# A change to a kernel

A Trainium2 kernel in Tile for eight cores. Each change is traced through the code before it is run; then its result is given, and at the end why.

## The inputs

From the reference program:

~~~python
D_MODEL = 1024
BATCH = 1
SEQ = 1024
DEPTH = 1
SSM_WIDTH = D_MODEL // 4
SSM_GROUP = 16
SSM_GROUPS = SSM_WIDTH // SSM_GROUP
SSM_STATE = 64
RET_HEAD_DIM = 64
RET_WIDTH = D_MODEL // 4
RET_HEADS = RET_WIDTH // RET_HEAD_DIM
RET_CHUNK = 128
ATT_HEAD_DIM = 64
ATT_WIDTH = D_MODEL // 2
ATT_HEADS = ATT_WIDTH // ATT_HEAD_DIM
DILATED_BRANCHES = ((128, 1), (512, 4), (2048, 16))
ATT_BLOCK = 128
MIX_WIDTH = SSM_WIDTH + RET_WIDTH + ATT_WIDTH
IN_WIDTH = SSM_WIDTH + 4 * RET_WIDTH + 3 * ATT_WIDTH
D_FF = 4 * D_MODEL
DEEPNORM_ALPHA = (2 * DEPTH) ** 0.25
DEEPNORM_BETA = (8 * DEPTH) ** -0.25
LN_EPS = 1e-5
DT_MIN = 1e-3
DT_MAX = 1e-1
kernel_name = "hymba_s5_retnet_longnet_deepnorm"
_first_inputs = setup_float32
_narrow_inputs = setup_float32
~~~

The reference program's inputs, by name, type and shape, before any split over the cores:

~~~text
x: bfloat16 [1, 1024, 1024]
w_in: bfloat16 [1, 1024, 2816]
ssm_lambda_re: bfloat16 [1, 16, 64]
ssm_lambda_im: bfloat16 [1, 16, 64]
ssm_b_re: bfloat16 [1, 16, 64, 16]
ssm_b_im: bfloat16 [1, 16, 64, 16]
ssm_c_re: bfloat16 [1, 16, 16, 64]
ssm_c_im: bfloat16 [1, 16, 16, 64]
ssm_d: bfloat16 [1, 256]
ssm_log_dt: bfloat16 [1, 16]
ssm_w_glu: bfloat16 [1, 256, 256]
ssm_b_glu: bfloat16 [1, 256]
ssm_out_norm: bfloat16 [1, 256]
ret_out_norm: bfloat16 [1, 256]
attn_out_norm: bfloat16 [1, 512]
w_out: bfloat16 [1, 1024, 1024]
ln1_w: bfloat16 [1, 1024]
ln1_b: bfloat16 [1, 1024]
mlp_w1: bfloat16 [1, 1024, 4096]
mlp_w2: bfloat16 [1, 4096, 1024]
ln2_w: bfloat16 [1, 1024]
ln2_b: bfloat16 [1, 1024]
~~~

## The kernel

This version passes the check below.

~~~python
import math
import ml_dtypes
import numpy as np
import concourse.bass as bass
from concourse import mybir
bf = mybir.dt.bfloat16
f32 = mybir.dt.float32
AF = mybir.ActivationFunctionType
OP = mybir.AluOpType
AX = mybir.AxisListType
GROUPS = [list(range(8))]
ALPHA = 2.0 ** 0.25
EPS = 1e-5
NEG = -1e30
NW2A = 8
TWO_PI = 2.0 * math.pi
MAGIC = 1.5 * 2.0 ** 23
def input_shard_spec():
    return {}
def _consts():
    i = np.arange(128)
    cols = {}
    eye = np.eye(128)
    q, k = i[:, None], i[None, :]
    prev = np.where(128 + q - k <= 128, -(128.0 + q - k), NEG)
    diag = np.where(q >= k, -(q - k).astype(float), NEG)
    par = np.where((q >= k) & (q % 2 == k % 2), -8.0 * (q - k), NEG)
    cols["eye"] = eye
    cols["att"] = np.concatenate([prev, diag, par], axis=1)
    x = np.arange(240)
    cols["w1h"] = (x[None, :] == (i // 8 + 112)[:, None]).astype(float)
    x = np.arange(192)
    cols["w2h"] = (x[None, :] == (i // 2 + 64)[:, None]).astype(float)
    x = np.arange(136)
    cols["zh"] = (x[None, :] == (8 * (i % 16) + 7)[:, None]).astype(float)
    x = np.arange(130)
    cols["zh2"] = (x[None, :] == (2 * (i % 64) + 1)[:, None]).astype(float)
    cols["m8"] = (np.arange(8)[None, :] == (i % 8)[:, None]).astype(float)
    cols["m2"] = (np.arange(2)[None, :] == (i % 2)[:, None]).astype(float)
    cols["n8"] = (np.arange(8)[None, :] == (i // 16)[:, None]).astype(float)
    cols["n2"] = (np.arange(2)[None, :] == (i // 64)[:, None]).astype(float)
    cols["blk"] = ((i[:, None] // 32) == (i[None, :] // 32)).astype(float) / 64.0
    cols["blk4"] = ((i[:, None] // 32) == np.arange(4)[None, :]).astype(float) / 64.0
    cols["ones"] = np.ones((128, 2))
    cols["rep"] = (i[:, None] == (i[None, :] % 32)).astype(float)
    cols["cmask"] = ((i[:, None] // 16) == np.arange(2)[None, :]).astype(float)
    off, o = {}, 0
    for n, a in cols.items():
        off[n] = (o, a.shape[1])
        o += a.shape[1]
    cb = np.concatenate(list(cols.values()), axis=1).astype(ml_dtypes.bfloat16)
    fc = {}
    fc["rdiff"] = np.where(k >= q, (k - q).astype(float), 1e6)
    fc["xi"] = np.broadcast_to(i[None, :] + 1.0, (128, 128))
    fc["zeta"] = (127.0 - i)[:, None]
    fc["j"] = np.broadcast_to(np.r_[np.arange(9.0), np.arange(7.0, -1.0, -1.0)][None, :], (128, 17))
    fc["mq"] = np.where(i < 64, 0.125, 0.0)[:, None]
    fc["mr"] = np.where(i < 64, 0.0, 0.125)[:, None]
    fc["c"] = np.broadcast_to(np.arange(128.0)[None, :], (128, 128))
    foff, o = {}, 0
    for n, a in fc.items():
        foff[n] = (o, a.shape[1])
        o += a.shape[1]
    cf = np.concatenate(list(fc.values()), axis=1).astype(np.float32)
    per = np.zeros((8, 4), np.float32)
    for p in range(8):
        lg = np.log(np.float32(1.0) - np.float32(2.0) ** np.float32(-5.0 - p // 2))
        per[p] = [lg, 2.0 ** -(p + 1.0), np.exp(np.float32(128.0) * lg), 4.0 * 2.0 ** -(p + 1.0)]
    return cb, off, cf, foff, per
def kernel(tc, ins, outs):
    nc = tc.nc
    V, S, P, T = nc.vector, nc.scalar, nc.gpsimd, nc.tensor
    out = outs[0]
    cb_np, cbo, cf_np, cfo, per_np = _consts()
    cb_d = nc.inline_tensor(cb_np, name="cb_tab")
    cf_d = nc.inline_tensor(cf_np, name="cf_tab")
    per_d = nc.inline_tensor(per_np, name="per_tab")
    from contextlib import ExitStack
    ET = mybir.EngineType
    with ExitStack() as es:
        cp = es.enter_context(tc.sbuf_pool(name="keep", bufs=1))
        early_cm = tc.sbuf_pool(name="early", bufs=1)
        ep_ = early_cm.__enter__()
        pp = es.enter_context(tc.psum_pool(name="ps", bufs=1))
        es.enter_context(tc.manual_schedule(engines={ET.PE, ET.DVE, ET.Activation}))
        def keep(shape, dt, name):
            return cp.tile(shape, dt, name=name)
        def early(shape, dt, name, tag=None, bufs=1):
            return ep_.tile(shape, dt, tag=tag or name, bufs=bufs, name=name)
        def psum(shape, dt=f32, tag="B"):
            return pp.tile(shape, dt, tag="ps" + tag, bufs={"A": 3, "B": 2}.get(tag, 1), name="ps")
        x = ins["x"][0]
        w_in = ins["w_in"][0].rearrange("(k p) c -> p k c", p=128)
        pid_a = nc.scalar.partition_id()
        pid_g = nc.gpsimd.partition_id()
        pid_s = nc.sync.partition_id()
        cb = keep([128, cb_np.shape[1]], bf, "cb")
        nc.sync.dma_start(out=cb[:, 0:128], in_=cb_d[:, 0:128])
        def C(n, a=0, b=None):
            o, w = cbo[n]
            return cb[:, o + a:o + (w if b is None else b)]
        xin = []
        for b in range(4):
            t = early([128, 2, 1024], bf, "xin", bufs=4)
            nc.sync.dma_start(out=t[:], in_=x[256 * b:256 * b + 256, :].rearrange("(b p) f -> p b f", p=128))
            xin += [t[:, 0, :], t[:, 1, :]]
        wz = early([128, 8, 384], bf, "wz")
        half = pid_a // 2
        lam = early([128, 2], bf, "lam")
        ldt = early([128, 1], bf, "ldt")
        cf = early([128, cf_np.shape[1]], f32, "cf")
        for g in range(2):
            nc.scalar.dma_start(out=ldt[64 * g:64 * g + 64, :], in_=ins["ssm_log_dt"][0:1, bass.ds(pid_a * 2 + g, 1)].to_broadcast([64, 1]))
        nc.scalar.dma_start(out=lam[:, 0:1], in_=ins["ssm_lambda_re"][0].rearrange("g n -> (g n)")[bass.ds(pid_a * 128, 128)].rearrange("(p o) -> p o", o=1))
        nc.scalar.dma_start(out=lam[:, 1:2], in_=ins["ssm_lambda_im"][0].rearrange("g n -> (g n)")[bass.ds(pid_a * 128, 128)].rearrange("(p o) -> p o", o=1))
        nc.scalar.dma_start(out=cf[:], in_=cf_d[:, :])
        for j in range(3):
            nc.scalar.dma_start(out=wz[:, :, 128 * j:128 * j + 64], in_=w_in[:, :, bass.ds(pid_a * 64 + 1280 + 512 * j, 64)])
            if j < 2:
                nc.scalar.dma_start(out=wz[:, :, 128 * j + 64:128 * j + 128], in_=w_in[:, :, bass.ds(half * 64 + 256 + 256 * j, 64)])
        nc.gpsimd.dma_start(out=wz[:, :, 320:352], in_=w_in[:, :, bass.ds(pid_g * 32 + 768, 32)])
        nc.gpsimd.dma_start(out=wz[:, :, 352:384], in_=w_in[:, :, bass.ds(pid_g * 32, 32)])
        per = keep([128, 4], f32, "per")
        nc.gpsimd.dma_start(out=per[:], in_=per_d[bass.ds(pid_g, 1), :].to_broadcast([128, 4]))
        braw = early([128, 2, 16], bf, "braw")
        craw = early([32, 2, 64], bf, "craw")
        dsk = early([32, 1], bf, "dsk")
        for ri, (bn, cn) in enumerate((("ssm_b_re", "ssm_c_re"), ("ssm_b_im", "ssm_c_im"))):
            nc.gpsimd.dma_start(out=braw[:, ri, :], in_=ins[bn][0, bass.ds(pid_g * 2, 2)].rearrange("g p h -> (g p) h"))
            nc.gpsimd.dma_start(out=craw[:, ri, :], in_=ins[cn][0, bass.ds(pid_g * 2, 2)].rearrange("g h p -> (g h) p"))
        nc.gpsimd.dma_start(out=dsk[:], in_=ins["ssm_d"][0, bass.ds(pid_g * 32, 32)].rearrange("(p o) -> p o", o=1))
        def F(n, a=0, b=None):
            o, w = cfo[n]
            return cf[:, o + a:o + (w if b is None else b)]
        bbd = early([128, 2, 32], bf, "bbd")
        V.memset(bbd[:], 0.0)
        cnat = early([32, 2, 2, 64], bf, "cnat")
        nc.sync.dma_start(out=cb[:, 128:], in_=cb_d[:, 128:])
        xo = keep([128, 1024], bf, "xo")
        nc.sync.dma_start(out=xo[:], in_=x[bass.ds(pid_s * 128, 128), :])
        wrg = keep([128, 8, 256], bf, "wrg")
        nc.sync.dma_start(out=wrg[:], in_=w_in[:, :, 1024:1280])
        wglu = keep([128, 2, 256], bf, "wglu")
        bglu = keep([128, 2], bf, "bglu")
        nc.sync.dma_start(out=wglu[:], in_=ins["ssm_w_glu"][0].rearrange("(q s) c -> q s c", s=2))
        nc.sync.dma_start(out=bglu[:], in_=ins["ssm_b_glu"][0].rearrange("(q s) -> q s", s=2))
        nwb = keep([128, 8], bf, "nwb")
        for nm_, a, n in (("attn_out_norm", 0, 4), ("ret_out_norm", 4, 2), ("ssm_out_norm", 6, 2)):
            nc.sync.dma_start(out=nwb[:, a:a + n], in_=ins[nm_][0].rearrange("(q s) -> q s", s=n))
        ln1 = keep([128, 2, 8], bf, "ln1")
        nc.sync.dma_start(out=ln1[:, 0, :], in_=ins["ln1_w"][0].rearrange("(k p) -> p k", p=128))
        nc.sync.dma_start(out=ln1[:, 1, :], in_=ins["ln1_b"][0].rearrange("(k p) -> p k", p=128))
        bulk = []
        def big(dst, src):
            d_ = nc.sync.dma_start(out=dst, in_=src)
            if len(bulk) >= 2:
                tc.add_manual_dep(d_.ins, bulk[-2].ins.name, mybir.DependencyInfo(mybir.DependencyClass.Sync, mybir.DependencyReason.DATA),
                                  reason="two bulk loads in flight")
            bulk.append(d_)
        wo = cp.tile([128, 8, 1024], bf, tag="wo", name="wo")
        w_out = ins["w_out"][0]
        big(wo[:, 4:6, :], w_out[256:512, :].rearrange("(q s) c -> q s c", s=2))
        big(wo[:, 6:8, :], w_out[0:256, :].rearrange("(q s) c -> q s c", s=2))
        big(wo[:, 0:4, :], w_out[512:1024, :].rearrange("(q s) c -> q s c", s=4))
        w1 = keep([128, 8, 4096], bf, "w1")
        w1d = ins["mlp_w1"][0].rearrange("(k p) c -> p k c", p=128)
        for j in range(8):
            big(w1[:, :, 512 * j:512 * j + 512], w1d[:, :, 512 * j:512 * j + 512])
        w2a = keep([128, NW2A, 1024], bf, "w2a")
        w2d = ins["mlp_w2"][0].rearrange("(f p) c -> p f c", p=128)
        for j in range(NW2A // 4):
            big(w2a[:, 4 * j:4 * j + 4, :], w2d[:, 4 * j:4 * j + 4, :])
        send = keep([128, 8, 128], bf, "send")
        sflat = send[:].rearrange("p r t -> p (r t)")
        xT = early([128, 8, 1024], bf, "xT")
        z = [early([128, 1024], bf, "z%d" % c) for c in range(3)]
        zr = early([128, 1024], bf, "zr")
        def do_x(b, on_act):
            tp = psum([128, 8, 128], bf)
            for k in range(8):
                T.transpose(tp[:, k, :], xin[b][:, 128 * k:128 * k + 128], C("eye"))
            (S.copy if on_act else V.tensor_copy)(xT[:, :, 128 * b:128 * b + 128], tp[:])
        def do_z(hb, c, on_act):
            zp = psum([128, 512], tag="po%d" % (1 + c % 2) if hb else "A")
            for k in range(8):
                T.matmul(zp[:], lhsT=wz[:, k, 128 * c:128 * c + 128], rhs=xT[:, k, 512 * hb:512 * hb + 512],
                         start=k == 0, stop=k == 7)
            dst = z[c][:, 512 * hb:512 * hb + 512]
            if c == 0:
                V.tensor_scalar(dst, zp[:], F("mq"), None, OP.mult)
                S.activation(zr[:, 512 * hb:512 * hb + 512], zp[:], AF.Identity, scale=F("mr"))
            elif on_act:
                S.copy(dst, zp[:])
            else:
                V.tensor_copy(dst, zp[:])
        lamf = early([128, 2], f32, "lamf")
        dt = early([128, 1], f32, "dt")
        lt = early([128, 2], f32, "lt")
        th = early([128, 1], f32, "th")
        ang = early([128, 2, 17], f32, "ang")
        trg = early([128, 2, 17], f32, "trg")
        phi = early([128, 1], f32, "phi")
        cang = early([128, 2, 128], f32, "cang")
        rot = early([128, 3, 128], f32, "rot")
        mag = early([128, 17], f32, "mag")
        dmat = early([128, 128], bf, "dmat")
        xi = early([128, 128], bf, "xi")
        zeta = early([128, 1], f32, "zeta")
        abias = early([128, 640], bf, "abias")
        apw = early([128, 2, 17], f32, "apw")
        rho = early([128, 2, 128], f32, "rho")
        fr = early([128, 8], f32, "fr")
        bb = early([128, 2, 32], f32, "bb")
        t32 = early([128, 2, 32], f32, "t32")
        bbb = early([128, 2, 32], bf, "bbb")
        cc = early([128, 2, 32], f32, "cc")
        G = early([128, 2, 12, 32], bf, "G")
        gt = early([128, 4, 9, 32], f32, "gt")
        et = early([128, 2, 8, 32], bf, "et")
        E = early([128, 4, 128], bf, "E")
        tm = early([128, 256], bf, "tm")
        dskf = early([128, 1], f32, "dskf")
        def reduce_angle(dst, src, shape, n):
            k_ = early(shape, f32, "ang" + n)
            V.tensor_scalar(k_[:], src, 1.0 / TWO_PI, MAGIC, OP.mult, OP.add)
            V.tensor_scalar(k_[:], k_[:], MAGIC, None, OP.subtract)
            c1 = 6.28125
            c2 = float(np.float32(TWO_PI - c1))
            V.scalar_tensor_tensor(dst, k_[:], -c1, src, OP.mult, OP.add)
            V.scalar_tensor_tensor(dst, k_[:], -c2, dst, OP.mult, OP.add)
            V.tensor_scalar(dst, dst, 3.141592, -3.141592, OP.min, OP.max)
        def tables_dt():
            S.activation(dt[:], ldt[:], AF.Exp)
            V.tensor_copy(lamf[:], lam[:])
            V.tensor_scalar(lt[:], lamf[:], dt[:], None, OP.mult)
            S.activation(mag[:], F("j"), AF.Exp, scale=lt[:, 0:1])
        def tables_ret():
            S.activation(dmat[:], F("rdiff"), AF.Exp, scale=per[:, 0:1])
            S.activation(xi[:], F("xi"), AF.Exp, scale=per[:, 0:1])
            S.activation(zeta[:], F("zeta"), AF.Exp, scale=per[:, 0:1])
        def tables_angle():
            reduce_angle(th[:], lt[:, 1:2], [128, 1], "a")
            V.tensor_scalar(ang[:, 1, :], F("j"), th[:], None, OP.mult)
            V.tensor_scalar(ang[:, 0, :], F("j"), th[:], math.pi / 2, OP.mult, OP.add)
            reduce_angle(trg[:], ang[:], [128, 2, 17], "b")
            V.tensor_copy(phi[:], trg[:, 1, 8:9])
            V.tensor_scalar(cang[:, 0, :], F("c"), phi[:], math.pi / 2, OP.mult, OP.add)
            V.tensor_scalar(cang[:, 1, :], F("c"), phi[:], None, OP.mult)
            reduce_angle(cang[:], cang[:], [128, 2, 128], "c")
            S.activation(trg[:], trg[:], AF.Sin)
            S.activation(rot[:, 0:2, :], cang[:], AF.Sin)
        def att_tables():
            V.tensor_scalar(abias[:, 0:256], C("att", 0, 256), per[:, 1:2], None, OP.mult)
            V.tensor_scalar(abias[:, 256:512], C("att", 0, 256), per[:, 3:4], None, OP.mult)
            V.tensor_scalar(abias[:, 512:640], C("att", 256, 384), per[:, 1:2], None, OP.mult)
        def tables_small():
            P.tensor_scalar(rot[:, 2, :], rot[:, 1, :], -1.0, None, OP.mult)
            V.tensor_tensor(apw[:], trg[:], mag[:].unsqueeze(1).to_broadcast([128, 2, 17]), OP.mult)
            P.memset(rho[:], 0.0)
            P.tensor_scalar(rho[:], rho[:], mag[:, 8:9], None, OP.add)
            P.memset(rho[:, 1, 0:1], 0.0)
            V.tensor_scalar(fr[:, 0:1], apw[:, 0, 1:2], -1.0, None, OP.add)
            V.tensor_tensor(fr[:, 1:2], lamf[:, 0:1], lamf[:, 0:1], OP.mult)
            V.scalar_tensor_tensor(fr[:, 1:2], lamf[:, 1:2], lamf[:, 1:2], fr[:, 1:2], OP.mult, OP.add)
            V.reciprocal(fr[:, 2:3], fr[:, 1:2])
            V.tensor_tensor(fr[:, 3:4], apw[:, 1, 1:2], lamf[:, 1:2], OP.mult)
            V.scalar_tensor_tensor(fr[:, 3:4], fr[:, 0:1], lamf[:, 0:1], fr[:, 3:4], OP.mult, OP.add)
            V.tensor_tensor(fr[:, 4:5], fr[:, 3:4], fr[:, 2:3], OP.mult)
            V.tensor_tensor(fr[:, 5:6], fr[:, 0:1], lamf[:, 1:2], OP.mult)
            V.scalar_tensor_tensor(fr[:, 5:6], apw[:, 1, 1:2], lamf[:, 0:1], fr[:, 5:6], OP.mult, OP.subtract)
            V.tensor_tensor(fr[:, 6:7], fr[:, 5:6], fr[:, 2:3], OP.mult)
            for g in range(2):
                V.tensor_copy(bbd[64 * g:64 * g + 64, :, 16 * g:16 * g + 16], braw[64 * g:64 * g + 64])
            V.tensor_scalar(t32[:, 0, :], bbd[:, 1, :], fr[:, 6:7], None, OP.mult)
            V.tensor_scalar(t32[:, 1, :], bbd[:, 0, :], fr[:, 6:7], None, OP.mult)
            V.scalar_tensor_tensor(bb[:, 0, :], bbd[:, 0, :], fr[:, 4:5], t32[:, 0, :], OP.mult, OP.subtract)
            V.scalar_tensor_tensor(bb[:, 1, :], bbd[:, 1, :], fr[:, 4:5], t32[:, 1, :], OP.mult, OP.add)
            V.tensor_copy(bbb[:], bb[:])
        def tables_c():
            V.tensor_tensor(cnat[:], craw[:].unsqueeze(2).to_broadcast([32, 2, 2, 64]),
                            C("cmask")[0:32].unsqueeze(1).unsqueeze(3).to_broadcast([32, 2, 2, 64]), OP.mult)
            cps = psum([128, 2, 32], bf)
            for ri in range(2):
                T.transpose(cps[:, ri, :], cnat[:, ri].rearrange("p g n -> p (g n)"), C("eye", 0, 32)[0:32, :])
            V.tensor_copy(cc[:], cps[:])
            dps = psum([128, 2])
            T.matmul(dps[:, 0:1], lhsT=C("rep")[0:32], rhs=dsk[:], start=True, stop=True)
            V.tensor_copy(dskf[:], dps[:, 0:1])
        def tables_big():
            def bj(a, n):
                return a.unsqueeze(2).to_broadcast([128, n, 32])
            def bc(a, n):
                return a.unsqueeze(1).to_broadcast([128, n, 32])
            gt2 = early([128, 4, 8, 32], f32, "gt2", tag="xin", bufs=4)
            P.memset(G[:, :, 0:3, :], 0.0)
            ar, ai = apw[:, 0, 9:17], apw[:, 1, 9:17]
            P.tensor_tensor(gt2[:, 0], bj(ar, 8), bc(bb[:, 0, :], 8), OP.mult)
            P.tensor_tensor(gt2[:, 1], bj(ai, 8), bc(bb[:, 1, :], 8), OP.mult)
            P.tensor_tensor(gt2[:, 2], bj(ar, 8), bc(bb[:, 1, :], 8), OP.mult)
            P.tensor_tensor(gt2[:, 3], bj(ai, 8), bc(bb[:, 0, :], 8), OP.mult)
            P.tensor_tensor(et[:, 0], gt2[:, 0], gt2[:, 1], OP.subtract)
            P.tensor_tensor(et[:, 1], gt2[:, 2], gt2[:, 3], OP.add)
            ar, ai = apw[:, 0, 0:9], apw[:, 1, 0:9]
            V.tensor_tensor(gt[:, 0], bj(ar, 9), bc(cc[:, 0, :], 9), OP.mult)
            V.tensor_tensor(gt[:, 1], bj(ai, 9), bc(cc[:, 1, :], 9), OP.mult)
            V.tensor_tensor(gt[:, 2], bj(ar, 9), bc(cc[:, 1, :], 9), OP.mult)
            V.tensor_tensor(gt[:, 3], bj(ai, 9), bc(cc[:, 0, :], 9), OP.mult)
            V.tensor_tensor(G[:, 0, 3:12, :], gt[:, 0], gt[:, 1], OP.subtract)
            V.scalar_tensor_tensor(G[:, 1, 3:12, :], gt[:, 2], -1.0, gt[:, 3], OP.mult, OP.subtract)
        def tables_pe():
            tps = psum([128, 256])
            for tau in range(4):
                for ri in range(2):
                    T.matmul(tps[32 * tau:32 * tau + 32, :], lhsT=bbb[:, ri, :],
                             rhs=G[:, ri, 3 - tau:11 - tau, :].rearrange("p j c -> p (j c)"),
                             start=ri == 0, stop=ri == 1, tile_position=(0, 32 * tau))
            V.tensor_copy(tm[:], tps[:])
            eps_ps = psum([128, 4, 128], bf)
            for ri in range(2):
                for h in range(2):
                    T.transpose(eps_ps[:, 2 * ri + h, :], et[:, ri, 4 * h:4 * h + 4, :].rearrange("p t c -> p (t c)"), C("eye"))
            V.tensor_copy(E[:], eps_ps[:])
        v1 = early([128, 8, 96], bf, "v1")
        v2 = early([128, 8, 64], bf, "v2")
        v3 = early([128, 8, 64], bf, "v3")
        kz = early([128, 8, 128], bf, "kz")
        zc = z[2]
        def do_v1(h):
            vp = psum([128, 4, 128], bf)
            for i_ in range(4):
                n = 4 * h + i_
                T.transpose(vp[:, i_, :], zc[:, 128 * n:128 * n + 128], C("eye"))
            V.tensor_copy(v1[:, 4 * h:4 * h + 4], vp[:, :, 0:96])
        def do_v2(h):
            zc2 = zc[:].rearrange("p (n i r) -> p n r i", n=2, r=4)
            vp = psum([128, 4, 128], bf)
            for r in range(4):
                T.transpose(vp[:, r, :], zc2[:, h, r, :], C("eye"))
            S.copy(v2[:, 4 * h:4 * h + 4], vp[:, :, 0:64])
        def do_v3():
            zc3 = zc[:].rearrange("p (i r) -> p r i", r=8)
            vp = psum([128, 8, 128], bf)
            for r in range(8):
                T.transpose(vp[:, r, :], zc3[:, r, :], C("eye"))
            S.copy(v3[:], vp[:, :, 0:64])
        u = early([128, 2, 128], bf, "u")
        r1 = early([128, 2, 128], f32, "r1")
        r2 = early([128, 2, 128], f32, "r2")
        ws = early([128, 2, 128], f32, "ws")
        sp = early([128, 2, 128], bf, "sp")
        y = early([128, 256], f32, "y")
        y2 = early([128, 256], f32, "y2")
        ge = early([128, 256], bf, "ge")
        def tab(i0):
            return rot[:, i0, :].unsqueeze(1).to_broadcast([128, 2, 128])
        def ssm_u():
            up = psum([128, 2, 128])
            zu = zc[96:128, :].rearrange("p (c h t) -> p h t c", h=2, t=4)
            for tau in range(4):
                for h in range(2):
                    T.matmul(up[32 * tau:32 * tau + 32, h, :], lhsT=C("eye", 96, 128)[96:128, :], rhs=zu[:, h, tau, :],
                             start=True, stop=True, tile_position=(96, 32 * tau))
            V.tensor_copy(u[:], up[:])
        def ssm_e():
            ep = psum([128, 2, 128])
            for ri in range(2):
                for h in range(2):
                    T.matmul(ep[:, ri, :], lhsT=E[:, 2 * ri + h, :], rhs=u[:, h, :], start=h == 0, stop=h == 1)
            V.tensor_tensor(r1[:], ep[:], tab(0), OP.mult)
            V.tensor_tensor(r2[:, 0, :], ep[:, 1, :], rot[:, 1, :], OP.mult)
            V.tensor_tensor(r2[:, 1, :], ep[:, 0, :], rot[:, 2, :], OP.mult)
            P.tensor_tensor(r1[:], r1[:], r2[:], OP.add)
        def ssm_scan():
            V.tensor_tensor_scan(ws[:].rearrange("p a b -> p (a b)"), rho[:].rearrange("p a b -> p (a b)"),
                                 r1[:].rearrange("p a b -> p (a b)"), 0.0, OP.mult, OP.add)
            P.tensor_tensor(r1[:], ws[:], tab(0), OP.mult)
            P.tensor_tensor(r2[:, 0, :], ws[:, 1, :], rot[:, 2, :], OP.mult)
            P.tensor_tensor(r2[:, 1, :], ws[:, 0, :], rot[:, 1, :], OP.mult)
            P.memset(sp[:, :, 0:1], 0.0)
            P.tensor_tensor(sp[:, :, 1:128], r1[:, :, 0:127], r2[:, :, 0:127], OP.add)
        def ssm_y():
            yp = psum([128, 2, 128])
            for h in range(2):
                T.matmul(yp[:, h, :], lhsT=tm[:, 128 * h:128 * h + 128], rhs=u[:, 0, :], start=True, stop=False)
                if h == 1:
                    T.matmul(yp[:, h, :], lhsT=tm[:, 0:128], rhs=u[:, 1, :], start=False, stop=False)
                for ri in range(2):
                    T.matmul(yp[:, h, :], lhsT=G[:, ri, 4 + 4 * h:8 + 4 * h, :].rearrange("p j c -> p (j c)"), rhs=sp[:, ri, :],
                             start=False, stop=ri == 1)
            V.scalar_tensor_tensor(y[:], u[:].rearrange("p a b -> p (a b)"), dskf[:], yp[:].rearrange("p a b -> p (a b)"), OP.mult, OP.add)
            P.tensor_tensor(y2[:], y[:], y[:], OP.mult)
            P.tensor_scalar(y2[:], y2[:], 0.044715, 1.0, OP.mult, OP.add)
            P.tensor_tensor(y2[:], y2[:], y[:], OP.mult)
        def ssm_out():
            S.activation(y2[:], y2[:], AF.Tanh, scale=0.7978845608028654)
            sv = sflat[96:128, :].rearrange("p (c h t) -> p h t c", h=2, t=4)
            V.scalar_tensor_tensor(ge[:], y2[:], 1.0, y[:], OP.add, OP.mult)
            for tau in range(4):
                src = ge[32 * tau:32 * tau + 32, :].rearrange("p (h c) -> p h c", h=2)
                if tau % 2:
                    S.activation(sv[:, :, tau, :], src, AF.Copy, scale=0.5)
                else:
                    V.tensor_scalar(sv[:, :, tau, :], src, 0.5, None, OP.mult)
        pass
        rqx = early([128, 8, 128], bf, "rqx", tag="wz")
        sds = []
        rsb = early([128, 8, 96], bf, "rsb")
        gtab = early([128, 32, 7], f32, "gtab")
        def ret_tables():
            P.memset(rsb[:], 0.0)
            P.memset(gtab[:], 0.0)
            P.tensor_scalar(gtab[:], gtab[:], per[:, 2:3], None, OP.add)
            P.memset(gtab[:, :, 0:1], 0.0)
        def ret_kz():
            vp = psum([128, 8, 128], bf)
            for n in range(8):
                T.transpose(vp[:, n, :], z[1][:, 128 * n:128 * n + 128], C("eye"))
            V.tensor_scalar(kz[:], vp[:], zeta[:], None, OP.mult)
            P.tensor_tensor(rqx[:], zr[:].rearrange("p (n q) -> p n q", n=8),
                            xi[:].unsqueeze(1).to_broadcast([128, 8, 128]), OP.mult)
        def ret_kv():
            kvp = psum([128, 32, 7])
            for n in range(7):
                T.matmul(kvp[:, :, n], lhsT=kz[:, n, :], rhs=v1[:, n, 64:96], start=True, stop=True)
            rst = early([128, 32, 7], f32, "rst")
            V.tensor_tensor_scan(rst[64:128].rearrange("p a b -> p (a b)"), gtab[64:128].rearrange("p a b -> p (a b)"),
                                 kvp[64:128].rearrange("p a b -> p (a b)"), 0.0, OP.mult, OP.add)
            P.tensor_copy(rsb[64:128, 1:8, 64:96], rst[64:128].rearrange("p e n -> p n e"))
        def ret_s(hb):
            if not sds:
                sds.append(early([128, 8, 128], bf, "sd", tag="xin", bufs=4))
            sd = sds[0]
            sp_ = psum([128, 4, 128])
            for n in range(4 * hb, 4 * hb + 4):
                T.matmul(sp_[:, n - 4 * hb, :], lhsT=z[1][:, 128 * n:128 * n + 128], rhs=zr[:, 128 * n:128 * n + 128],
                         start=True, stop=True)
            V.tensor_tensor(sd[:, 4 * hb:4 * hb + 4, :], sp_[:], dmat[:].unsqueeze(1).to_broadcast([128, 4, 128]), OP.mult)
        def ret_o(hb):
            op_ = psum([128, 4, 128])
            for n in range(4 * hb, 4 * hb + 4):
                T.matmul(op_[0:96, n - 4 * hb, :], lhsT=v1[:, n, :], rhs=sds[0][:, n, :], start=True, stop=n == 0)
                if n:
                    T.matmul(op_[0:96, n - 4 * hb, :], lhsT=rsb[:, n, :], rhs=rqx[:, n, :], start=False, stop=True)
            S.copy(sflat[64:96, 512 * hb:512 * hb + 512], op_[64:96].rearrange("p n q -> p (n q)"))
        q, k = z[0][:], z[1][:]
        q2 = q.rearrange("p (n i r) -> p n r i", n=2, r=4)
        k2 = k.rearrange("p (i r) -> p r i", r=4)
        q3 = q.rearrange("p (i r) -> p r i", r=8)
        k3 = k.rearrange("p (i r) -> p r i", r=8)
        blocks = {}
        for n in range(8):
            lo = 128 * max(n - 1, 0)
            blocks[n] = (q[:, 128 * n:128 * n + 128], k[:, lo:128 * n + 128], (0, 256) if n else (128, 256),
                         [v1[:, m, 0:64] for m in ((n - 1, n) if n else (n,))])
        for n in range(2):
            for r in range(4):
                blocks[8 + 4 * n + r] = (q2[:, n, r, :], k2[:, r, 0:128 * (n + 1)], (256, 512) if n else (384, 512),
                                         [v2[:, 4 * m + r, :] for m in ((0, 1) if n else (0,))])
        for c in range(8):
            blocks[16 + c] = (q3[:, c, :], k3[:, c, :], (512, 640), [v3[:, c, :]])
        gl = [[0], [1, 2], [3], [8, 9, 10, 11], [16, 17, 18, 19], [20, 21, 22, 23], [12, 13], [14, 15], [4, 5], [6, 7]]
        mb = early([128, 24], bf, "mb")
        nm = early([128, 24], f32, "nm")
        lsum = early([128, 24], f32, "lsum")
        po = [psum([128, 8, 64], tag="po0")]
        X1 = early([128, 2, 8, 8], bf, "X1")
        X2 = early([128, 2, 2, 2, 4], bf, "X2")
        hm = early([128, 3, 8], f32, "hm")
        hM = early([128, 8], f32, "hM")
        he = early([128, 3, 8], f32, "he")
        hl = early([128, 3, 8], f32, "hl")
        hw = early([128, 3, 8], f32, "hw")
        hb2 = early([128, 8], bf, "hb2")
        P.memset(hw[:], 0.0)
        Y1 = early([128, 8, 8], bf, "Y1")
        osc = early([128, 3, 8, 64], bf, "osc")
        P.memset(osc[:, 2], 0.0)
        def hub(si, src, h):
            V.tensor_tensor(X1[:, si, 4 * h:4 * h + 4], src[:, 4 * h:4 * h + 4].unsqueeze(2).to_broadcast([128, 4, 8]),
                            C("m8").unsqueeze(1).to_broadcast([128, 4, 8]), OP.mult)
            V.tensor_tensor(X2[:, si, h], src[:, 8 + 4 * h:12 + 4 * h].unsqueeze(1).to_broadcast([128, 2, 4]),
                            C("m2").unsqueeze(2).to_broadcast([128, 2, 4]), OP.mult)
            hp = psum([128, 2, 8])
            for i_ in range(4):
                n = 4 * h + i_
                T.matmul(hp[:, 0], lhsT=C("w1h", 112 - 16 * n, 240 - 16 * n), rhs=X1[:, si, n], start=i_ == 0, stop=False)
            T.matmul(hp[:, 1], lhsT=C("w2h", 64 - 64 * h, 192 - 64 * h), rhs=X2[:, si, h].rearrange("p b r -> p (b r)"),
                     start=False, stop=True)
            return hp
        def merge_max(h):
            r = slice(64 * h, 64 * h + 64)
            hp = hub(0, mb, h)
            V.tensor_copy(hm[r, 0:2], hp[r])
            V.tensor_copy(hm[r, 2], mb[r, 16:24])
            V.tensor_tensor(hM[r], hm[r, 0], hm[r, 1], OP.max)
            V.tensor_tensor(hM[r], hM[r], hm[r, 2], OP.max)
            V.tensor_tensor(he[r], hm[r], hM[r].unsqueeze(1).to_broadcast([64, 3, 8]), OP.subtract)
            S.activation(he[r], he[r], AF.Exp)
        wbs = {}
        def merge_a(h):
            r = slice(64 * h, 64 * h + 64)
            V.tensor_tensor(hl[r, 2], lsum[r, 16:24], he[r, 2], OP.mult)
            hp = hub(1, lsum, h)
            V.tensor_tensor(hl[r, 0:2], hp[r], he[r, 0:2], OP.mult)
            V.tensor_tensor(hl[r, 0], hl[r, 0], hl[r, 1], OP.add)
            V.tensor_tensor(hl[r, 0], hl[r, 0], hl[r, 2], OP.add)
            V.reciprocal(hl[r, 1], hl[r, 0])
            V.tensor_tensor(hw[r], he[r], hl[r, 1].unsqueeze(1).to_broadcast([64, 3, 8]), OP.mult)
            V.tensor_tensor(Y1[:, :, 4 * h:4 * h + 4], hw[:, 0].unsqueeze(2).to_broadcast([128, 8, 4]),
                            C("n8", 4 * h, 4 * h + 4).unsqueeze(1).to_broadcast([128, 8, 4]), OP.mult)
            V.tensor_tensor(hb2[:], hw[:, 1], C("n2", h, h + 1).to_broadcast([128, 8]), OP.mult)
            bp = psum([128, 2, 4])
            for c in range(8):
                T.matmul(bp[:, 0], lhsT=C("zh", 7 - c, 135 - c), rhs=Y1[:, c, 4 * h:4 * h + 4], start=c == 0, stop=False)
            for b in range(2):
                T.matmul(bp[:, 1], lhsT=C("zh2", 1 - b, 129 - b), rhs=hb2[:, 4 * b:4 * b + 4], start=False, stop=b == 1)
            wb = early([128, 2, 4], f32, "wb%d" % h)
            V.tensor_copy(wb[:], bp[:])
            wbs[h] = wb
        def merge_b(h):
            r = slice(64 * h, 64 * h + 64)
            wb = wbs[h]
            hs = slice(4 * h, 4 * h + 4)
            V.tensor_tensor(osc[r, 2], po[2][r], hw[r, 2].unsqueeze(2).to_broadcast([64, 8, 64]), OP.mult)
            for br in range(2):
                V.tensor_tensor(osc[:, br, hs], po[br][:, hs], wb[:, br].unsqueeze(2).to_broadcast([128, 4, 64]), OP.mult)
            mp = psum([128, 512], tag="A")
            m3 = mp[0:64, :].rearrange("p (i r) -> p r i", r=8)
            for c in range(8):
                T.matmul(m3[:, c, :], lhsT=osc[:, 2, c, :], rhs=C("eye", 64 * h, 64 * h + 64), start=c == 0, stop=False)
            for i_ in range(4):
                T.matmul(mp[0:64, 128 * i_:128 * i_ + 128], lhsT=osc[:, 0, 4 * h + i_, :], rhs=C("eye"), start=False, stop=False)
            m2 = mp[0:64, :].rearrange("p (i r) -> p r i", r=4)
            for i_ in range(4):
                T.matmul(m2[:, i_, :], lhsT=osc[:, 1, 4 * h + i_, :], rhs=C("eye"), start=False, stop=i_ == 3)
            S.copy(sflat[0:64, 512 * h:512 * h + 512], mp[0:64, :])
        def scores(gi):
            g = gl[gi]
            w = blocks[g[0]][2][1] - blocks[g[0]][2][0]
            nb = len(g)
            sps = psum([128, nb, w], tag="A")
            for i_, b in enumerate(g):
                qa, ka, (b0, b1), vs = blocks[b]
                T.matmul(sps[:, i_, :], lhsT=qa, rhs=ka, start=True, stop=False)
                T.matmul(sps[:, i_, :], lhsT=C("eye"), rhs=abias[:, b0:b1], start=False, stop=True)
            cs = slice(g[0], g[0] + nb)
            V.tensor_reduce(mb[:, cs], sps[:], AX.X, OP.max)
            V.tensor_scalar(nm[:, cs], mb[:, cs], -1.0, None, OP.mult)
            pr = early([128, nb, w], bf, "pr", bufs=3)
            for i_, b in enumerate(g):
                S.activation(pr[:, i_, :], sps[:, i_, :], AF.Exp, bias=nm[:, b:b + 1], accum_out=lsum[:, b:b + 1])
            return pr, nb * w // 128
        def ptrans(st_):
            pr, ns = st_
            ptp = psum([128, ns, 128], bf, tag="A")
            prf = pr[:].rearrange("p a (b c) -> p (a b) c", c=128)
            for s_ in range(ns):
                T.transpose(ptp[:, s_, :], prf[:, s_, :], C("eye"))
            pt = early([128, ns, 128], bf, "pt", bufs=3)
            V.tensor_copy(pt[:], ptp[:])
            return pt
        def pvmm(gi, pt):
            s_ = 0
            for b in gl[gi]:
                vs = blocks[b][3]
                for vi, va in enumerate(vs):
                    T.matmul(po[b // 8][:, b % 8, :], lhsT=pt[:, s_, :], rhs=va, start=vi == 0, stop=vi == len(vs) - 1)
                    s_ += 1
        xoT = keep([128, 8, 128], bf, "xoT")
        gate = keep([128, 2, 128], f32, "gate")
        nwf = keep([128, 8], f32, "nwf")
        mh = keep([128, 4], f32, "mh")
        bgf = keep([128, 2], f32, "bgf")
        wrgv = wrg[:].rearrange("p k (q s) -> p k s q", s=2)
        def do_gate():
            tp = psum([128, 8, 128], bf)
            for k_ in range(8):
                T.transpose(tp[:, k_, :], xo[:, 128 * k_:128 * k_ + 128], C("eye"))
            S.copy(xoT[:], tp[:])
            gp = psum([128, 2, 128])
            for s in range(2):
                for k_ in range(8):
                    T.matmul(gp[:, s, :], lhsT=wrgv[:, k_, s], rhs=xoT[:, k_, :], start=k_ == 0, stop=k_ == 7)
            S.activation(gate[:], gp[:], AF.Tanh, scale=0.5)
            V.scalar_tensor_tensor(gate[:], gate[:], 1.0, gp[:], OP.add, OP.mult)
        def own_consts():
            P.tensor_copy(nwf[:, 0:4], nwb[:, 0:4])
            P.tensor_scalar(nwf[:, 4:8], nwb[:, 4:8], 0.5, None, OP.mult)
            P.memset(mh[:], -0.5)
            P.tensor_scalar(bgf[:], bglu[:], 0.5, None, OP.mult)
        SC, PT = {}, {}
        def sc(g):
            SC[g] = scores(g)
        def tr(g):
            PT[g] = ptrans(SC[g])
        def pv(g):
            pvmm(g, PT[g])
        rb = keep([128, 4, 128], bf, "rb")
        ab = keep([128, 4, 128], bf, "ab")
        do_x(0, 0)
        do_x(1, 0)
        tables_dt()
        do_x(2, 0)
        do_x(3, 1)
        tables_angle()
        do_z(0, 0, 1)
        do_z(0, 1, 1)
        do_x(4, 0)
        do_z(0, 2, 1)
        do_x(5, 0)
        do_x(6, 1)
        do_x(7, 0)
        tables_ret()
        att_tables()
        do_v1(0)
        do_v2(0)
        sc(0)
        sc(1)
        own_consts()
        ret_tables()
        do_z(1, 0, 0)
        tr(0)
        sc(2)
        pv(0)
        tables_small()
        do_z(1, 1, 1)
        tr(1)
        sc(3)
        pv(1)
        tables_c()
        do_z(1, 2, 0)
        po.extend(psum([128, 8, 64], tag="po%d" % i_) for i_ in (1, 2))
        tr(2)
        do_v3()
        sc(4)
        pv(2)
        tr(3)
        sc(5)
        pv(3)
        tables_big()
        ssm_u()
        do_v1(1)
        do_v2(1)
        ret_kz()
        do_gate()
        tr(4)
        sc(6)
        pv(4)
        tables_pe()
        ret_s(0)
        tr(5)
        sc(7)
        pv(5)
        ssm_e()
        ret_kv()
        merge_max(0)
        tr(6)
        sc(8)
        pv(6)
        ssm_scan()
        ret_s(1)
        ret_o(0)
        tr(7)
        sc(9)
        pv(7)
        merge_a(0)
        ssm_y()
        ret_o(1)
        merge_b(0)
        tr(8)
        merge_max(1)
        pv(8)
        ssm_out()
        with tc.collective(replica_groups=GROUPS, shared_outs=[rb[:], ab[:]], sems=2) as ccol:
            ra, rc = ccol.sems
            inc = 0
            for a in range(2):
                inc += ccol.remote_dma_broadcast_einops(rb[:, 2 * a:2 * a + 2], send[64 + 32 * a:96 + 32 * a], remote_sem=ra,
                                                        rearrange="R (p s) S f -> S (R p) s f", sizes={"p": 16})
            ccol.wait_inc(ra, inc, acquire=[rb[:]])
            tr(9)
            pv(9)
            merge_a(1)
            merge_b(1)
            inc = ccol.remote_dma_broadcast_einops(ab[:], send[0:64], remote_sem=rc, rearrange="R (p s) S f -> S (R p) s f", sizes={"p": 16})
            gate_dma = ccol.last_trigger
            ccol.wait_inc(rc, inc, acquire=[ab[:]])
        early_cm.__exit__(None, None, None)
        lp = es.enter_context(tc.sbuf_pool(name="late", bufs=1, reuse_waits="tile"))
        def late(shape, dt, name):
            return lp.tile(shape, dt, name=name)
        lnb = late([128, 4, 1024], bf, "lnb")
        w2b = late([128, 32 - NW2A, 1024], bf, "w2b")
        def behind_exchange(d_):
            tc.add_manual_dep(d_.ins, gate_dma.ins.name, mybir.DependencyInfo(mybir.DependencyClass.Sync, mybir.DependencyReason.DATA),
                              reason="weights behind the exchange")
        for j in range(NW2A // 4, 8):
            behind_exchange(nc.sync.dma_start(out=w2b[:, 4 * j - NW2A:4 * j + 4 - NW2A, :], in_=w2d[:, 4 * j:4 * j + 4, :]))
            if j == NW2A // 4:
                for q_, nm_ in enumerate(("ln1_w", "ln1_b", "ln2_w", "ln2_b")):
                    behind_exchange(nc.sync.dma_start(out=lnb[:, q_, :], in_=ins[nm_][0:1, :].to_broadcast([128, 1024])))
        ym = keep([128, 4, 128], bf, "ym")
        mp = psum([128, 128])
        for s in range(2):
            T.matmul(mp[:], lhsT=C("blk"), rhs=rb[:, s, :], start=s == 0, stop=s == 1)
        d = late([128, 2, 128], f32, "d")
        V.tensor_tensor(d[:], rb[:, 0:2, :], mp[:].unsqueeze(1).to_broadcast([128, 2, 128]), OP.subtract)
        dq = late([128, 2, 128], bf, "dq")
        S.activation(dq[:], d[:], AF.Square)
        vp2 = psum([128, 4])
        for s in range(2):
            T.matmul(vp2[:], lhsT=dq[:, s, :], rhs=C("blk4"), start=s == 0, stop=s == 1)
        rs = keep([128, 4], f32, "rs")
        V.tensor_scalar(rs[:], vp2[:], EPS, None, OP.add)
        P.tensor_tensor(rs[:], rs[:], mh[:], OP.pow)
        rsx = keep([128, 4, 32], bf, "rsx")
        V.tensor_copy(rsx[:], rs[:].unsqueeze(2).to_broadcast([128, 4, 32]))
        rsp = psum([128, 128])
        T.matmul(rsp[:], lhsT=rsx[:].rearrange("p a b -> p (a b)"), rhs=C("eye"), start=True, stop=True)
        V.tensor_tensor(d[:], d[:], rsp[:].unsqueeze(1).to_broadcast([128, 2, 128]), OP.mult)
        for s in range(2):
            V.scalar_tensor_tensor(ym[:, s, :], d[:, s, :], nwf[:, 4 + s:5 + s], gate[:, s, :], OP.mult, OP.mult)
        wglv = wglu[:].rearrange("p k (q s) -> p k s q", s=2)
        sg = psum([128, 2, 128])
        for so in range(2):
            for s in range(2):
                T.matmul(sg[:, so, :], lhsT=wglv[:, s, so], rhs=rb[:, 2 + s, :], start=s == 0, stop=s == 1)
        se = late([128, 2, 128], f32, "se")
        for s in range(2):
            S.activation(se[:, s, :], sg[:, s, :], AF.Tanh, bias=bgf[:, s:s + 1], scale=0.5)
        V.scalar_tensor_tensor(se[:], se[:], 1.0, rb[:, 2:4, :], OP.add, OP.mult)
        sqs = late([128, 2, 128], bf, "sqs")
        S.activation(sqs[:], se[:], AF.Square)
        for s in range(2):
            V.tensor_scalar(ym[:, 2 + s, :], se[:, s, :], nwf[:, 6 + s:7 + s], None, OP.mult)
        rp = psum([128, 2])
        for s in range(2):
            T.matmul(rp[:, 0:1], lhsT=sqs[:, s, :], rhs=C("ones", 0, 1), start=s == 0, stop=s == 1)
        rn = keep([128, 2], f32, "rn")
        def rms(dst, src, scale):
            V.tensor_scalar(dst, src, scale, EPS, OP.mult, OP.add)
            P.tensor_tensor(dst, dst, mh[:, 0:1], OP.pow)
        rms(rn[:, 0:1], rp[:, 0:1], 1.0 / 1024)
        acc = late([128, 1024], f32, "acc")
        for hf in range(2):
            cs = slice(512 * hf, 512 * hf + 512)
            hps = psum([128, 512], tag="A")
            for s in range(2):
                T.matmul(hps[:], lhsT=ym[:, s, :], rhs=wo[:, 4 + s, cs], start=s == 0, stop=s == 1)
            V.scalar_tensor_tensor(acc[:, cs], xo[:, cs], ALPHA, hps[:], OP.mult, OP.add)
        for hf in range(2):
            cs = slice(512 * hf, 512 * hf + 512)
            hps = psum([128, 512], tag="A")
            for s in range(2):
                T.matmul(hps[:], lhsT=ym[:, 2 + s, :], rhs=wo[:, 6 + s, cs], start=s == 0, stop=s == 1)
            V.scalar_tensor_tensor(acc[:, cs], hps[:], rn[:, 0:1], acc[:, cs], OP.mult, OP.add)
        abw = late([128, 4, 128], bf, "abw")
        for s in range(4):
            V.tensor_scalar(abw[:, s, :], ab[:, s, :], nwf[:, s:s + 1], None, OP.mult)
        asq = late([128, 4, 128], bf, "asq")
        S.activation(asq[:], ab[:], AF.Square)
        rp = psum([128, 2])
        for s in range(4):
            T.matmul(rp[:, 0:1], lhsT=asq[:, s, :], rhs=C("ones", 0, 1), start=s == 0, stop=s == 3)
        rms(rn[:, 1:2], rp[:, 0:1], 1.0 / 512)
        st = keep([128, 2, 6], f32, "st")
        for hf in range(2):
            cs = slice(512 * hf, 512 * hf + 512)
            hps = psum([128, 512], tag="A")
            for s in range(4):
                T.matmul(hps[:], lhsT=abw[:, s, :], rhs=wo[:, s, cs], start=s == 0, stop=s == 3)
            V.scalar_tensor_tensor(acc[:, cs], hps[:], rn[:, 1:2], acc[:, cs], OP.mult, OP.add)
            V.bn_stats(st[:, hf, :], acc[:, cs])
        mv = keep([128, 2], f32, "mv")
        V.bn_aggr(mv[:], st[:].rearrange("p a b -> p (a b)"))
        rsd = keep([128, 1], f32, "rsd")
        rms(rsd[:], mv[:, 1:2], 1.0)
        xn = late([128, 1024], bf, "xn")
        x1T = late([128, 8, 128], bf, "x1T")
        lnc = late([128, 2, 8], f32, "lnc")
        V.tensor_copy(lnc[:], ln1[:])
        nmr = late([128, 1], f32, "nmr")
        V.scalar_tensor_tensor(nmr[:], mv[:, 0:1], -1.0, rsd[:], OP.mult, OP.mult)
        V.tensor_scalar(xn[:, 0:512], acc[:, 0:512], mv[:, 0:1], rsd[:], OP.subtract, OP.mult)
        S.activation(xn[:, 512:1024], acc[:, 512:1024], AF.Identity, scale=rsd[:], bias=nmr[:])
        for hf in range(2):
            tp = psum([128, 4, 128], bf)
            for k_ in range(4):
                c_ = 128 * (4 * hf + k_)
                T.transpose(tp[:, k_, :], xn[:, c_:c_ + 128], C("eye"))
            for k_ in range(4):
                q_ = 4 * hf + k_
                if hf:
                    S.activation(x1T[:, q_, :], tp[:, k_, :], AF.Identity, scale=lnc[:, 0, q_:q_ + 1], bias=lnc[:, 1, q_:q_ + 1])
                else:
                    V.tensor_scalar(x1T[:, q_, :], tp[:, k_, :], lnc[:, 0, q_:q_ + 1], lnc[:, 1, q_:q_ + 1], OP.mult, OP.add)
        x1 = late([128, 1024], bf, "x1")
        P.tensor_tensor(x1[:], xn[:], lnb[:, 0, :], OP.mult)
        P.tensor_tensor(x1[:], x1[:], lnb[:, 1, :], OP.add)
        h1 = late([128, 32, 128], bf, "h1")
        for j in range(8):
            hps = psum([128, 4, 128], tag="A")
            for i_ in range(4):
                f = 4 * j + i_
                for k_ in range(8):
                    T.matmul(hps[:, i_, :], lhsT=w1[:, k_, 128 * f:128 * f + 128], rhs=x1T[:, k_, :], start=k_ == 0, stop=k_ == 7)
            rl = lp.tile([128, 4, 128], bf, tag="rl", bufs=2, name="rl")
            S.activation(rl[:], hps[:], AF.Relu)
            V.tensor_tensor(h1[:, 4 * j:4 * j + 4, :], rl[:], rl[:], OP.mult)
        y2s = late([128, 1024], f32, "y2s")
        st2 = late([128, 2, 6], f32, "st2")
        for hf in range(2):
            cs = slice(512 * hf, 512 * hf + 512)
            hps = psum([128, 512], tag="po%d" % hf)
            for f in range(32):
                T.matmul(hps[:], lhsT=h1[:, f, :], rhs=w2a[:, f, cs] if f < NW2A else w2b[:, f - NW2A, cs], start=f == 0, stop=f == 31)
            V.scalar_tensor_tensor(y2s[:, cs], x1[:, cs], ALPHA, hps[:], OP.mult, OP.add)
            V.bn_stats(st2[:, hf, :], y2s[:, cs])
        mv2 = late([128, 2], f32, "mv2")
        V.bn_aggr(mv2[:], st2[:].rearrange("p a b -> p (a b)"))
        rsd2 = late([128, 1], f32, "rsd2")
        rms(rsd2[:], mv2[:, 1:2], 1.0)
        on = late([128, 1024], bf, "on")
        for hf in range(2):
            cs = slice(512 * hf, 512 * hf + 512)
            V.tensor_scalar(on[:, cs], y2s[:, cs], mv2[:, 0:1], rsd2[:], OP.subtract, OP.mult)
            V.tensor_tensor(on[:, cs], on[:, cs], lnb[:, 2, cs], OP.mult)
            V.tensor_tensor(on[:, cs], on[:, cs], lnb[:, 3, cs], OP.add)
        gat = cp.tile([128, 8, 1024], bf, tag="wo", name="gat")
        with tc.collective(replica_groups=GROUPS, shared_outs=[gat[:]], sems=1) as ccol:
            (recv,) = ccol.sems
            inc = ccol.remote_dma_broadcast_einops(gat[:], on[:], remote_sem=recv, repeat="R p f -> S p R f")
            ccol.wait_inc(recv, inc, acquire=[gat[:]])
        nc.sync.dma_start(out=out[0].rearrange("(r p) f -> p r f", r=8, p=128), in_=gat[:])
~~~

## The check

Each version is built for the chip and then run in the instruction-level simulator with its race detector on. The run must end, and the outputs must be finite and agree with the reference within bounds. A version can fail by a data race, a semaphore race, a deadlock, NaN or inf, wrong values, a read of memory that it has not written, or a refusal by the build. The simulator fills memory that was never written with NaN and refuses most reads of bytes that still belong to an earlier tile. Tile gives a tile its slot at its first write; tiles of one tag take their slots in the order in which the code first writes them, while other ready work may be reordered; a deadlock over slots is found when the kernel is built. The race detector takes semaphore waits and drains, with what follows from them, as order. Queue order serves between TensorE's matmuls and transposes, except in the row-tile case below; on another engine it does not order a compute instruction's write after an earlier compute instruction's read, whatever the distance. It also counts as data races, when nothing orders them, two engines on one PSUM bank and 32-partition quadrant, reads included; two matmuls from different row tiles of one tiling mode into one bank and quadrant; and two Pool instructions in which different Q7 cores both read or both write the same 16 partitions, the cores being counted from each operand's start partition. A wait on an engine's compute instruction covers its earlier compute instructions. Most reads of SBUF or PSUM bytes last written under another tensor's name are refused, padding included.

## Change 1, to the kernel above

~~~diff
--- before.py
+++ after.py
@@ -3,6 +3,7 @@
 import numpy as np
 import concourse.bass as bass
 from concourse import mybir
+from concourse.replica_groups import get_cc_xor_peer_info
 bf = mybir.dt.bfloat16
 f32 = mybir.dt.float32
 AF = mybir.ActivationFunctionType
@@ -797,6 +798,8 @@
         x1 = late([128, 1024], bf, "x1")
         P.tensor_tensor(x1[:], xn[:], lnb[:, 0, :], OP.mult)
         P.tensor_tensor(x1[:], x1[:], lnb[:, 1, :], OP.add)
+        gat = cp.tile([128, 8, 1024], bf, tag="wo", name="gat")
+        P.memset(gat[:], 0.0)
         h1 = late([128, 32, 128], bf, "h1")
         for j in range(8):
             hps = psum([128, 4, 128], tag="A")
@@ -808,27 +811,37 @@
             S.activation(rl[:], hps[:], AF.Relu)
             V.tensor_tensor(h1[:, 4 * j:4 * j + 4, :], rl[:], rl[:], OP.mult)
         y2s = late([128, 1024], f32, "y2s")
-        st2 = late([128, 2, 6], f32, "st2")
-        for hf in range(2):
-            cs = slice(512 * hf, 512 * hf + 512)
-            hps = psum([128, 512], tag="po%d" % hf)
+        st2 = late([128, 3, 6], f32, "st2")
+        for q_, (c0, c1) in enumerate(((0, 512), (512, 768), (768, 1024))):
+            cs = slice(c0, c1)
+            hps = psum([128, c1 - c0], tag="po%d" % q_)
             for f in range(32):
                 T.matmul(hps[:], lhsT=h1[:, f, :], rhs=w2a[:, f, cs] if f < NW2A else w2b[:, f - NW2A, cs], start=f == 0, stop=f == 31)
             V.scalar_tensor_tensor(y2s[:, cs], x1[:, cs], ALPHA, hps[:], OP.mult, OP.add)
-            V.bn_stats(st2[:, hf, :], y2s[:, cs])
+            V.bn_stats(st2[:, q_, :], y2s[:, cs])
         mv2 = late([128, 2], f32, "mv2")
         V.bn_aggr(mv2[:], st2[:].rearrange("p a b -> p (a b)"))
         rsd2 = late([128, 1], f32, "rsd2")
         rms(rsd2[:], mv2[:, 1:2], 1.0)
+        nmr2 = late([128, 1], f32, "nmr2")
+        V.scalar_tensor_tensor(nmr2[:], mv2[:, 0:1], -1.0, rsd2[:], OP.mult, OP.mult)
         on = late([128, 1024], bf, "on")
-        for hf in range(2):
-            cs = slice(512 * hf, 512 * hf + 512)
-            V.tensor_scalar(on[:, cs], y2s[:, cs], mv2[:, 0:1], rsd2[:], OP.subtract, OP.mult)
+        halves = [slice(512 * hf, 512 * hf + 512) for hf in range(2)]
+        S.activation(on[:, halves[0]], y2s[:, halves[0]], AF.Identity, scale=rsd2[:], bias=nmr2[:])
+        V.tensor_scalar(on[:, halves[1]], y2s[:, halves[1]], mv2[:, 0:1], rsd2[:], OP.subtract, OP.mult)
+        for cs in halves:
             V.tensor_tensor(on[:, cs], on[:, cs], lnb[:, 2, cs], OP.mult)
             V.tensor_tensor(on[:, cs], on[:, cs], lnb[:, 3, cs], OP.add)
-        gat = cp.tile([128, 8, 1024], bf, tag="wo", name="gat")
-        with tc.collective(replica_groups=GROUPS, shared_outs=[gat[:]], sems=1) as ccol:
-            (recv,) = ccol.sems
-            inc = ccol.remote_dma_broadcast_einops(gat[:], on[:], remote_sem=recv, repeat="R p f -> S p R f")
-            ccol.wait_inc(recv, inc, acquire=[gat[:]])
-        nc.sync.dma_start(out=out[0].rearrange("(r p) f -> p r f", r=8, p=128), in_=gat[:])
+        with tc.collective(replica_groups=GROUPS, shared_outs=[gat[:]], sems=2) as ccol:
+            for arm in tc.SwitchCoreId([ET.Pool]):
+                rank = arm.logical % 8
+                to = get_cc_xor_peer_info(arm.logical, rank, node_id_4=arm.node_id_4)
+                for hf, cs in enumerate(halves):
+                    ccol.remote_dma(gat[:, rank, cs], on[:, cs], remote_sem=ccol.sems[hf], pid=to.peer_pid, routing_id=to.peer_routing_id,
+                                    dma_engine_mask=to.peer_dma_mask)
+                if rank == 0:
+                    n_inc = sum(bin(get_cc_xor_peer_info(arm.logical ^ r, r, node_id_4=arm.node_id_4).peer_dma_mask).count("1") for r in range(8))
+                    for hf, cs in enumerate(halves):
+                        ccol.wait_inc(ccol.sems[hf], n_inc, acquire=[gat[:, :, cs]])
+        for cs in halves:
+            nc.sync.dma_start(out=out[0].rearrange("(r p) f -> p r f", r=8, p=128)[:, :, cs], in_=gat[:, :, cs])
~~~

### Trace

1. Hunks in order.
 - Import of `get_cc_xor_peer_info`.
 - `gat` (tag "wo", 16384 B per partition) moves up before `h1` and gets `P.memset(gat[:], 0.0)`.
 - MLP output: pieces 0:512, 512:768, 768:1024 in PSUM tags po0, po1, po2; `st2` grows to [128, 3, 6].
 - `nmr2` is new; normalisation of half 0 goes to ScalarE, half 1 stays on VectorE.
 - The broadcast of `on` becomes `remote_dma` inside `tc.SwitchCoreId([ET.Pool])`, two semaphores, one per half.
 - The output store becomes two DMAs of 512 columns each.

2. Slot of `gat`. Tag "wo" has one buffer, so the memset, now the first write, needs all readers of `wo` finished. Those are the matmuls with `wo[:, 4 + s, cs]`, `wo[:, 6 + s, cs]` and `wo[:, s, cs]`, all earlier in the code. Could Pool stand in the memset while a `wo` matmul needs a Pool result? The tag A tiles of the projection number 2 + 2 + 2 over three slots. The sixth needs the slot of the third, whose VectorE reader needs `rn[:, 0:1]`, which Pool computes in `rms`. The memset becomes ready only after the sixth tile's matmuls, so it cannot be ready ahead of that `rms`. `rms(rsd...)` needs nothing from the memset, nor the reverse. No cycle follows.

3. Pool neighbours. The memset covers partitions 0–127 from partition 0, as do the `x1` operations and `rms`, so each Q7 core keeps its own 16 partitions. The destination is SBUF, legal for Pool. The later `P.tensor_tensor(dst, dst, mh[:, 0:1], OP.pow)` for `rsd2` merely queues behind it.

4. PSUM. po0 holds 512 fp32, a full 2 KiB bank; po1 and po2 hold 256 fp32 each and are padded to a bank. The old holders are `po[0]`, `po[1]`, `po[2]`, last read by `merge_b(1)` through `osc`. Each new tile is written with `start=f == 0` over all its columns before VectorE reads exactly those columns. For q_=0, f=0 clears the bank and f=31 ends the group; q_=1 covers columns 512:768 and q_=2 covers 768:1024. Different banks let q_=1 matmuls run while VectorE reads po0. No column is left out and no bank has two open groups.

5. Statistics. `st2[:, q_, :]` for q_ = 0, 1, 2 fills all 18 values read by `bn_aggr`. Are unequal pieces, 512, 256 and 256, averaged as if equal? The Trainium skill does not say how `bn_aggr` weights. Six values per piece fit two triples of count, mean and spread, which would weight by count; no printed line shows equal weighting. This is a small remaining risk, not a finding.

6. Normalisation. `nmr2 = (mean * -1) * rsd2`, so ScalarE gives `rsd2*y - mean*rsd2`, equal to `(y - mean) * rsd2` up to rounding. Both pointers are [128, 1] fp32 in SBUF, legal: the Trainium skill's page on ScalarE activation LUTs allows per-partition scale and bias operands. `nmr2` and `rsd2` are written before the read, and Tile supplies the cross-engine waits. The two `tensor_tensor` on half 0 wait for ScalarE's write of `on[:, 0:512]`; half 1 is VectorE throughout. Every column of `on` is written before it is sent.

7. Space, since the kernel is large. The keep pool adds up to 117116 B: w1 65536, wo 16384, w2a 16384, and 18812 for the rest. The late pool, after the change, is 89244 B: w2b 49152, lnb 8192, h1 8192, acc 4096, y2s 4096, the others 15516. The sum is 206360 B. The Trainium skill's SBUF page gives about 208 KiB usable, so about 6,500 B remain; growth is 24 B for `st2` and 4 B for `nmr2`, before padding. `gat` shares the `wo` slot and adds nothing.

8. Destinations. For the arm with logical id 0, rank = 0 and the xor peer is 0. For id 3, rank 3 and 3 ^ 3 = 0. For id 7, 7 ^ 7 = 0. So every core sends its row block to core 0 only, into `gat[:, rank, cs]`: the eight blocks 0..7 are disjoint, each in two halves. This is a gather, no longer a broadcast.

9. Wait count. Core 0 waits for `n_inc`, the sum over r = 0..7 of the bits in the mask for `(arm.logical ^ r, r)`. With logical 0 that is the pair (r, r), the same arguments sender r uses. Could a semaphore be met by the wrong half? `ccol.sems[0]` receives only half 0 and `ccol.sems[1]` only half 1, each once per sender, so the full count means all eight senders of that half have landed, assuming one increment per mask bit. That accords with the Trainium skill's DMA page, where participating engines each post an increment. The remote helper's exact accounting is not printed.

10. Core 0's memset against incoming data. Peers write core 0's `gat`; does anything hold them behind its memset? `shared_outs=[gat[:]]` names the buffer to the collective, whose ready signals peers wait for, and the memset is an earlier traced access. The store then reads `gat[:, :, cs]` after `acquire=[gat[:, :, cs]]` on Pool. These lines give the order.

11. The removed wait. Cores 1–7 execute no `wait_inc`. Nothing is sent to their `gat`, so no incoming write races with their stores. Does their store read unwritten bytes? `P.memset(gat[:], 0.0)` writes all 8 × 1024 columns under the name `gat`, so the read is legal and finite. They store zeros to their own `out`, however; only core 0 holds the complete result. If the comparison took all eight outputs, seven would be wrong. The printed check does not say which core's output is compared. The memset serves only cores that receive nothing, and the gather is consistently built for core 0.

12. Final DMAs. The two stores have disjoint destination columns 0:512 and 512:1024 and run in units of 1024 B. `on` is not rewritten after the sends, so an in-flight read of it meets no local write.

13. Weighing. No deadlock, space failure, unwritten read or unordered access follows from the printed lines. The riskiest access is the remote write of `gat[:, rank, cs]` on core 0, closed by `shared_outs=[gat[:]]` on one side and the full-count `wait_inc` with acquire on the other. The chief doubt is wrong values if cores 1–7 are compared too; next are the remote increment count and `bn_aggr` weighting. The forecast is a pass, with wrong values the likeliest alternative.

Verdict before the run: it passes the check (chance of passing: 69 in 100).

### Result

The version passed the check.

## Why change 1 passed

A near version read memory that it had not written, or went out of bounds:

~~~text
concourse.bass_interp.WorkerFailure: Worker process crashed during simulation: 2 (exit code 1), 3 (exit code 1), 7 (exit code 1)
Worker 2 raised RuntimeError: Attempt to read data for sbuf tensor gat_1548 (id: 162) accessed memory that's potentially conflicting with
- wo_166 (line 161, id: 27)
(The other workers' errors are in this exception's `raised`, and on stderr.)
~~~

From that version to this one:

~~~diff
--- before.py
+++ after.py
@@ -799,4 +799,6 @@
         P.tensor_tensor(x1[:], xn[:], lnb[:, 0, :], OP.mult)
         P.tensor_tensor(x1[:], x1[:], lnb[:, 1, :], OP.add)
+        gat = cp.tile([128, 8, 1024], bf, tag="wo", name="gat")
+        P.memset(gat[:], 0.0)
         h1 = late([128, 32, 128], bf, "h1")
         for j in range(8):
@@ -825,5 +827,4 @@
         V.scalar_tensor_tensor(nmr2[:], mv2[:, 0:1], -1.0, rsd2[:], OP.mult, OP.mult)
         on = late([128, 1024], bf, "on")
-        gat = cp.tile([128, 8, 1024], bf, tag="wo", name="gat")
         halves = [slice(512 * hf, 512 * hf + 512) for hf in range(2)]
         S.activation(on[:, halves[0]], y2s[:, halves[0]], AF.Identity, scale=rsd2[:], bias=nmr2[:])
~~~

On seven cores nothing writes `gat` remotely: with `rank = arm.logical % 8`, the xor peer is always core 0, so all eight senders push to core 0. Yet every core runs the stores `in_=gat[:, :, cs]`. The easiest break is there.

`P.memset(gat[:], 0.0)` closes it. It writes all 8 × 1024 columns under the name `gat` on every core, after the last matmul reading `wo`, whose slot `gat` takes through `tag="wo"`.

The near version lacks exactly that memset and creates `gat` after `on`. Its workers 2, 3 and 7 crashed, and in the one error printed, worker 2's, the read of `gat_1548` met bytes "potentially conflicting with" `wo_166`. These are receivers of nothing; core 0 is not among those named. The reading instruction is not printed, but the output stores are the only lines that read `gat`. The rule comes from the check: most reads of SBUF or PSUM bytes last written under another tensor's name are refused.

On core 0, `wait_inc` with `acquire=[gat[:, :, cs]]` makes the stores wait for all eight senders. The call sits only in the `rank == 0` arm, and it is declarative: elsewhere the join pads the count up to the largest arm's, so the other cores do not hang.

In the kernel before the change, the broadcast filled `gat` on every core.

On a chip. No chip run of this version is shown, and a pass in the simulator leaves that open.

The trace in hindsight. Step 11 decided it: cores 1–7 receive nothing, and the memset makes their store's read legal. One detail is false: step 10 puts the acquire "on Pool", but `wait_inc` here runs on no engine; it makes later accesses of the acquired buffer, here the stores on the sync queue, wait for the count. The order that step 10 concludes still holds. Steps 9 and 10 rested on helper internals, the increments per mask bit and the ready signals behind `shared_outs`. The result settles, for this run, the doubts over the increment count and the zeros stored by cores 1–7 in step 11; on the `bn_aggr` weighting in step 5 it shows only that the outputs stay within the bounds. The space sums in step 7 recount to 117116 B and 89244 B, with about 6,500 B left.

To carry over. When a broadcast into a reused slot becomes a gather to one core, check on every other core who writes the buffer, under its own name, before the unchanged store reads it.
